# A change to a kernel

A Trainium2 kernel in raw Bass. Each change is traced through the code before it is run; then its result is given, and at the end why.

## The inputs

From the reference program:

~~~python
D_MODEL = 1024
BATCH = 1
SEQ = 1024
DEPTH = 1
CHUNK = 64
Q_BLOCK = 128
EPS = 1e-6
GLA_HEADS = 4
GLA_DK = 64
GLA_DV = 128
GLA_RANK = 16
GLA_TAU = 16.0
SB_HEADS = 8
SB_DH = 64
MEM_LEN = 256
MEM_HEADS = 4
MEM_DH = D_MODEL // MEM_HEADS
PEER_HEADS = 8
PEER_NKEYS = 128
PEER_N = PEER_NKEYS * PEER_NKEYS
PEER_DQ = 256
PEER_TOPK = 16
PEER_TOK_BLOCK = 128
GLA_QK = GLA_HEADS * GLA_DK
GLA_V = GLA_HEADS * GLA_DV
SB_W = SB_HEADS * SB_DH
MIX_W = GLA_V + SB_W
_SPLIT_SIZES = (GLA_QK, GLA_QK, GLA_V, GLA_V, GLA_RANK, SB_W, SB_W, SB_W)
IN_COLS = sum(_SPLIT_SIZES)
kernel_name = "hybrid_gla_stickbreak_peer_block"
_drawn_inputs = setup_inputs
def setup_inputs(seed: int = 0) -> dict:
    key = jax.random.key(seed)
    ks = jax.random.split(key, 24)
    nrm = jax.random.normal
    f32 = jnp.float32
    L, D = DEPTH, D_MODEL
    def gain(k, shape):
        return 1.0 + 0.02 * nrm(k, shape, f32)
    return {
        "x": nrm(ks[0], (BATCH, SEQ, D), f32),
        "mem": nrm(ks[1], (BATCH, MEM_LEN, D), f32),
        "g_mix": gain(ks[2], (L, D)),
        "w_in": nrm(ks[3], (L, D, IN_COLS), f32) * D ** -0.5,
        "w_alpha_up": nrm(ks[4], (L, GLA_RANK, GLA_QK), f32) * GLA_RANK ** -0.5,
        "b_alpha": 0.1 * nrm(ks[5], (L, GLA_QK), f32),
        "g_gla_out": gain(ks[6], (L, GLA_DV)),
        "w_out": nrm(ks[7], (L, MIX_W, D), f32) * MIX_W ** -0.5,
        "g_mem_q": gain(ks[8], (L, D)),
        "g_mem_kv": gain(ks[9], (L, D)),
        "w_mq": nrm(ks[10], (L, D, D), f32) * D ** -0.5,
        "w_mkv": nrm(ks[11], (L, D, 2 * D), f32) * D ** -0.5,
        "w_mo": nrm(ks[12], (L, D, D), f32) * D ** -0.5,
        "g_ffn": gain(ks[13], (L, D)),
        "w_pq": nrm(ks[14], (L, D, PEER_HEADS * PEER_DQ), f32) * D ** -0.5,
        "sub_keys": nrm(ks[15], (L, PEER_HEADS, 2, PEER_NKEYS, PEER_DQ // 2), f32) * (PEER_DQ // 2) ** -0.5,
        "peer_u": nrm(ks[16], (L, PEER_N, D), f32) * D ** -0.5,
        "peer_v": nrm(ks[17], (L, PEER_N, D), f32) * (PEER_HEADS * PEER_TOPK) ** -0.5,
        "g_final": gain(ks[18], (D,)),
    }
def setup_inputs(seed=0):
    import zlib
    import numpy as np
    out = dict(_drawn_inputs(seed))
    spreads = {}
    factors = {'g_mix': 2.894,
     'b_alpha': 3.241,
     'g_gla_out': 6.735,
     'g_mem_q': 8.0,
     'g_mem_kv': 8.0,
     'g_ffn': 64.0,
     'g_final': 8.446}
    for name, (base, spread) in spreads.items():
        noise = np.random.default_rng([zlib.crc32(name.encode()), seed]).standard_normal(out[name].shape)
        drawn = base * np.exp(spread * noise) if base else spread * noise
        out[name] = __import__('jax').numpy.asarray(drawn.astype(out[name].dtype))
    for name, factor in factors.items():
        out[name] = (out[name] * factor).astype(out[name].dtype)
    return out
~~~

## The kernel

This version passes the check below. Parts that the changes do not touch are left out, as marked.

~~~python
from contextlib import ExitStack
import concourse.bass as bass
from concourse import mybir
F32 = mybir.dt.float32
F32R = mybir.dt.float32r
U32 = mybir.dt.uint32
ALU = mybir.AluOpType
ACT = mybir.ActivationFunctionType
AX = mybir.AxisListType.X
ds = bass.ds
P = 128
SEQ = 1024
# ... lines 13 to 18 left out
CHUNK = 64
# ... lines 20 to 24 left out
PH, NKEYS, TOPK = 8, 128, 16
# ... lines 26 to 42 left out
class Core:
# ... lines 44 to 50 left out
    def sem(self, name):
        self.phase_sems.append(self.nc.alloc_semaphore(name=name))
# ... lines 53 to 112 left out
    for _ in range(2):
# ... lines 114 to 117 left out
def norm_phase(co, name, tok, nb, gain, place, rstd, loads=(), sums=None):
# ... lines 119 to 126 left out
    S = 2
    with ExitStack() as cx:
# ... lines 129 to 145 left out
        def _(act):
# ... lines 147 to 156 left out
            def scale(b, s):
                act.wait_ge(turned, b + 1)
                nc.scalar.activation(xs[:, s, :], tok(b), ACT.Copy,
                                     scale=rstd[:, ds(b, 1)]).then_inc(scaled, 1)
# ... lines 161 to 168 left out
        def _(dve):
# ... lines 170 to 182 left out
            def take(b, s):
                dve.wait_ge(turned, b + (1 + S))
                dve.wait_ge(parted, b + 1)
                nc.vector.tensor_tensor(full[:, s, :, :], pt[s][:, :, :], gain(b).unsqueeze(2).broadcast_to([P, KT, P]),
                                        ALU.mult).then_inc(gained, 1)
# ... lines 188 to 204 left out
class Weights:
    def __init__(self, co, name, ctx, n, per, piece, raw_slots=4, U=4, side=None, split_slots=2, raw=None, later=False):
        self.co, self.n, self.per, self.piece, self.R, self.U = co, n, per, piece, raw_slots, U
        sem = lambda what: co.nc.alloc_semaphore(name=f"{name}_{what}")
        self.landed = [sem(f"landed{j}") for j in range(raw_slots)]
# ... lines 210 to 212 left out
        self.name, self.fetched, self.pre = name, False, 0
# ... lines 214 to 223 left out
    def load(self, sp, m, r):
        sp.dma_start(self.raw[:, r, :], self.piece(m)).then_inc(self.landed[r], 16)
# ... lines 226 to 229 left out
    def loads(self, sp, others=None):
        U, R, n = self.U, self.R, self.n
# ... lines 232 to 243 left out
    def highs(self, act, n, j):
        act.wait_ge(self.landed[j % self.R], self.turn(n, j))
        if n >= self.V:
            act.wait_ge(self.used, self.per * (n + 3 - self.V))
        high(self.co.nc, self.hi[:, j % self.V, :], self.raw[:, j % self.R, :]).then_inc(self.hi_ready, 1)
    def turn(self, n, j):
        return (n - j) * (16 // self.R) + 16 * (j // self.R + 1)
    def lows(self, dve, n, j):
        dve.wait_ge(self.hi_ready, n + 1)
        low(self.co.nc, self.lo[:, j % self.V, :], self.raw[:, j % self.R, :], self.hi[:, j % self.V, :]).then_inc(self.ready, 1)
# ... lines 254 to 261 left out
    n_tiles, U = w.n, w.U
# ... lines 263 to 305 left out
def token_gemm_phase(co, name, x, nb, w, evac, loads=(), squares=None):
# ... lines 307 to 309 left out
    U = w.U
# ... lines 311 to 373 left out
def normed_values_phase(co, xv, piece, gain, place, x, rstd, xs, w_raw, heads):
# ... lines 375 to 378 left out
    S, BANKS = 2, 4
# ... lines 380 to 388 left out
    with ExitStack() as cx:
# ... lines 390 to 400 left out
        def _(sp):
            def tokens(p):
                sp.dma_start(co.H[:, pair(p), :], xv[:, pair(p), :]).then_inc(x_landed[p], 16)
            def weight(j):
                sp.dma_start(w_raw[:, j, :], piece(j)).then_inc(w_landed[j], 16)
# ... lines 406 to 414 left out
        def _(act):
# ... lines 416 to 428 left out
            def scale(b):
# ... lines 430 to 432 left out
                nc.scalar.activation(xs[:, b % S, :], tok(b), ACT.Copy, scale=rstd[:, b:b + 1]).then_inc(scaled, 1)
# ... lines 434 to 456 left out
        def _(dve):
# ... lines 458 to 472 left out
            def take(b):
                if b >= S:
                    dve.wait_ge(lo_ready, b - S + 1)
                dve.wait_ge(turned, b + 1)
                nc.vector.tensor_tensor(full[:, b % S, :, :], pt[b % S][:, :, :],
                                        gain.unsqueeze(2).broadcast_to([P, KT, P]), ALU.mult).then_inc(gained, 1)
# ... lines 479 to 546 left out
class BlocksNorm:
    def __init__(self, co, name, cx, tok, nb, gain, place, sums, rstd, S, per, xs=None, full=None):
        self.co, self.tok, self.nb, self.gain, self.place, self.S = co, tok, nb, gain, place, S
# ... lines 550 to 591 left out
    def take(self, dve, b):
        if b >= self.S:
            dve.wait_ge(self.lo_ready, b - self.S + 1)
        dve.wait_ge(self.turned, b + 1)
        self.co.nc.vector.tensor_tensor(self.full[:, b % self.S, :, :], self.pt[b % self.S][:, :, :],
                                        self.gain.unsqueeze(2).broadcast_to([P, KT, P]), ALU.mult).then_inc(self.gained, 1)
# ... lines 598 to 608 left out
    U = w.U
# ... lines 610 to 694 left out
def memory_keys_phase(co, x, w, out, tok, sums, gain, place, rstd, xs, full):
# ... lines 696 to 698 left out
    U, nb, FIRST = w.U, NB // 2, 3
# ... lines 700 to 753 left out
def memory_out_phase(co, parts, nb, w, add, sums, gain, rstd, xs, full):
# ... lines 755 to 758 left out
    U = w.U
# ... lines 760 to 762 left out
    with ExitStack() as cx:
# ... lines 764 to 775 left out
        def _(pe):
            def piece(b, n):
# ... lines 778 to 786 left out
            for n in range(U):
                pe.wait_ge(w.ready, n + 1)
                for b in range(nb):
                    piece(b, n).then_inc(piece_done, 1)
# ... lines 791 to 801 left out
        def _(act):
            act.preload_act_table_set(LN_EXP)
            link = Chain(act, squared)
            for n in range(w.pre, w.n):
                w.highs(act, n, n % U)
            for b in range(nb):
                act.wait_ge(bank_free, nb + b + 1)
                link(nc.scalar.activation(junk[:, :], tok(b), ACT.Square, accum_out=sums[:, b:b + 1]))
# ... lines 810 to 816 stand in the diff
            def empty(c, b):
                dve.wait_ge(piece_done, 2 * nb + U * nb + (b + 1 if c else b + 1 - nb))
                add(c, b, banks[b]).then_inc(bank_free, 1)
            for n in range(w.pre, w.n - 1):
                w.lows(dve, n, n % U)
            empty(0, 0)
            w.lows(dve, w.n - 1, (w.n - 1) % U)
            for b in range(1, nb):
                empty(0, b)
            for b in range(nb):
# ... lines 827 to 830 left out
                norm.variance(dve, b)
                norm.take(dve, b)
# ... lines 833 to 839 stand in the diff
    nc = co.nc
    sem = lambda n: co.sem(f"glafeat_{n}")
    w.begin()
    bank_full, bank_free = w.used, sem("bank_free")
    loaded, split, rank_full, rank_ready, gate_full, gate_ready, log_ready, reset_ready, done, act_done = (
        sem(n) for n in ("loaded", "split", "rank_full", "rank_ready", "gate_full", "gate_ready", "log_ready",
                         "reset_ready", "done", "act_done"))
    U = w.U
    blank = sem("blank")
    with ExitStack() as cx:
# ... lines 850 to 881 left out
        def _(pe):
# ... lines 883 to 892 left out
            def gates(p):
                if p:
                    pe.wait_ge(gate_ready, p)
# ... lines 896 to 903 left out
            pe.wait_ge(split, 2)
# ... lines 905 to 918 left out
        def _(act):
            act.preload_act_table_set(LN_EXP)
            link = Chain(act, act_done)
            def logs(p):
                mag = decay[:, p, :]
                act.wait_ge(gate_ready, p + 1)
# ... lines 925 to 931 left out
            high(nc, wr[:, :, 0:RANK], wa3).then_inc(split, 1)
            w.highs(act, 1, 1)
            for h in range(2):
                act.wait_ge(rank_full, h + 1)
                nc.scalar.activation(rank_t[:, h * HALF:(h + 1) * HALF], pr[0:WIDE, h * HALF:(h + 1) * HALF],
                                     ACT.Copy).then_inc(rank_ready, 1)
# ... lines 938 to 943 left out
        def _(dve):
# ... lines 945 to 949 left out
            def add(p):
                dve.wait_ge(gate_full, p + 1)
                nc.vector.tensor_scalar(gate[:, p, :], pg[:, :], ba[:, p:p + 1], None, ALU.add).then_inc(gate_ready, 1)
# ... lines 953 to 960 left out
            dve.wait_ge(split, 1)
            low(nc, wr[:, :, LOW:WIDE], wa3, wr[:, :, 0:RANK]).then_inc(split, 1)
# ... lines 963 to 975 left out
def gla_phase(co, feat, tok, decay, act_t, w, out):
    nc = co.nc
    sem = lambda n: co.sem(f"gla_{n}")
    args, exps, operands, values = sem("args"), sem("exps"), sem("operands"), sem("values")
    scores, turned, turned_sb, masked = sem("scores"), sem("turned"), sem("turned_sb"), sem("masked")
# ... lines 981 to 986 left out
    with ExitStack() as cx:
# ... lines 988 to 997 left out
        at = co.sb("gla_at", [P, 2, GLA_HEADS, P], ctx=cx)
        vb = co.sb("gla_vb", [P, 2, HALF], ctx=cx)
        state = co.sb("gla_state", [P, 2, 2, GLA_DV], ctx=cx)
        mask = co.sb("gla_mask", [P, 2, CHUNK], ctx=cx)
# ... lines 1002 to 1015 left out
        def _(pool):
# ... lines 1017 to 1019 left out
            pool.memset(mask[:, :, :], 1.0).then_inc(consts, 1)
            pool.wait_ge(consts, 2)
            pool.affine_select(out=mask[:, :, :], in_=mask[:, :, :], compare_op=ALU.is_ge, fill=0.0, base=0,
                               pattern=[[CHUNK, 2], [1, CHUNK]], channel_multiplier=-1).then_inc(consts, 1)
            def value(b, s):
                pool.tensor_copy(vb[:, s, :], tok[:, T_VG, ds(b, 1), :].rearrange("p o c -> p (o c)")).then_inc(values, 1)
# ... lines 1026 to 1032 left out
        def _(dve):
# ... lines 1034 to 1038 left out
            def operand(b, s):
# ... lines 1040 to 1057 left out
                dve.wait_ge(exps, 4 * b + 2)
# ... lines 1059 to 1062 left out
                dve.wait_ge(exps, 4 * b + 3)
# ... lines 1064 to 1067 left out
                dve.wait_ge(exps, 4 * b + 4)
# ... lines 1069 to 1075 left out
            def attend(b, s):
                link.restart()
                dve.wait_ge(scores, b + 1)
# ... lines 1079 to 1099 left out
        def _(act):
            def operand(b, s):
# ... lines 1102 to 1104 left out
                nc.scalar.activation(eq[:, :, :], eq[:, :, :], ACT.Exp, scale=1 / TAU).then_inc(exps, 1)
                nc.scalar.activation(ei[:, :, :], blk(decay, b), ACT.Exp, scale=1 / TAU).then_inc(exps, 1)
                act.wait_ge(args, 3 * b + 2)
                ekf = ek[:, :, :, :, :].rearrange("p a c u s -> p (a c u s)")
                nc.scalar.activation(ekf, ekf, ACT.Exp, scale=1 / TAU).then_inc(exps, 1)
# ... lines 1110 to 1113 left out
                nc.scalar.activation(ed[:, :, :], ed[:, :, :], ACT.Exp, scale=1 / TAU).then_inc(exps, 1)
            def attend(b, s):
                act.wait_ge(turned, b + 1)
                nc.scalar.activation(kt[:, s, :], pk[:, :], ACT.Copy).then_inc(turned_sb, 1)
                act.wait_ge(o_full, b + 1)
                ov = tok[:, T_VG, ds(b, 1), :].rearrange("p o (a h e) -> p (o a) h e", a=2, h=2)
                for h in range(2):
                    nc.scalar.activation(ov[:, :, h, :], po[h][:, :, :], ACT.Copy).then_inc(o_free, 1)
# ... lines 1122 to 1124 left out
        def _(pe):
# ... lines 1126 to 1135 left out
            for b in range(NB):
# ... lines 1137 to 1148 left out
                last.then_inc(scores, 1)
# ... lines 1150 to 1183 left out
def mixer_tokens_phase(co, x, w, heads, tok, sq, ms, small, gain, g_gla, mix_t, mix_b):
# ... lines 1185 to 1188 left out
    var_ready, guess_ready, gate_ready, done, act_done, loaded = (
        sem(n) for n in ("var_ready", "guess_ready", "gate_ready", "done", "act_done", "loaded"))
    gated, turned, hi_ready, lo_ready, values_full, values_taken = (
        sem(n) for n in ("gated", "turned", "hi_ready", "lo_ready", "values_full", "values_taken"))
    U = w.U
    S = NB // 2
    _, var, tmp, rstd = (small[:, j, :] for j in range(4))
    gate = tok[:, T_OG - 1, :, :]
    with ExitStack() as cx:
# ... lines 1198 to 1208 left out
        def _(pe):
            def piece(bank, b, j):
# ... lines 1211 to 1234 left out
            for j in range(U):
                pe.wait_ge(w.ready, j + 1)
                for b in range(NB):
                    piece(banks[b][:, :], b, j).then_inc(piece_done, 1)
# ... lines 1239 to 1244 left out
        def _(act):
# ... lines 1246 to 1253 left out
            for b in range(NB):
                act.wait_ge(bank_free, NB + b + 1)
                nc.scalar.activation(gate[:, b, :], gate[:, b, :], ACT.Silu).then_inc(gate_ready, 1)
# ... lines 1257 to 1263 left out
        def _(dve):
# ... lines 1265 to 1269 left out
            def take(b):
                dve.wait_ge(values_full, b + 1)
                nc.vector.tensor_copy(tok[:, T_VS - 1, b, :], banks[b % S][:, :]).then_inc(values_taken, 1)
            def gates(b):
                dve.wait_ge(gate_ready, b + 1)
# ... lines 1275 to 1304 left out
def stick_phase(co, feat, tok, spare, mix_t, negtri, negone, park, vcol):
# ... lines 1306 to 1315 left out
    S = 6
# ... lines 1317 to 1325 left out
    before = [max([n for n in range(m) if same(n, m)], default=None) for m in range(N)]
# ... lines 1327 to 1330 left out
    with ExitStack() as cx:
# ... lines 1332 to 1359 left out
        def _(pool):
            co.clear_stale(pool)
            pool.memset(zero[:, :], 0.0).then_inc(zeroed, 1)
            def strict(ap, c0, done):
                pool.affine_select(out=ap[:, c0:c0 + P], in_=ap[:, c0:c0 + P], compare_op=ALU.is_gt, fill=0.0,
                                   base=0, pattern=[[1, P]], channel_multiplier=-1).then_inc(done, 1)
# ... lines 1366 to 1375 left out
        def _(act):
            link = Chain(act, act_done)
            act.preload_act_table_set(LN_EXP)
            def queries(pr):
                nc.scalar.activation(feat[:, pr, 0:HALF], feat[:, pr, 0:HALF], ACT.Copy, scale=SB_DH ** -0.5).then_inc(q_ready, 1)
# ... lines 1381 to 1481 left out
def memory_attention_phase(co, q_t, nb, k_t, v, place):
# ... lines 1483 to 1489 left out
    with ExitStack() as cx:
# ... lines 1491 to 1504 left out
        def _(act):
            def exps(b, s):
                act.wait_ge(max_ready, b + 1)
                for h in range(MEM_HEADS):
                    nc.scalar.activation(pr[:, s, h, :], ps[s][:, h, :], ACT.Exp, bias=stat[:, s, 1, h:h + 1],
                                         scale=scale, accum_out=stat[:, s, 2, h:h + 1]).then_inc(probs, 1)
            def body(b, s, more):
                act.wait_ge(turned, b + 1)
                nc.scalar.activation(prt[:, :, :], pt[:, :, :], ACT.Copy).then_inc(turned_sb, 1)
# ... lines 1514 to 1585 left out
class Choice:
    Q = 4
    LOWEST = -3.0e38
    SIGNALS = ("s_ready", "best_ready", "exp_ready", "index_ready", "gate_ready")
# ... lines 1590 to 1592 left out
        self.s_in = sb("s_in", [P, 2, 2, NKEYS])
# ... lines 1594 to 1610 left out
    def exps(self, act, g, q, best_ready, exp_ready):
        act.wait_ge(best_ready, g + 1)
        self.nc.scalar.activation(self.best[:, q, :], self.best[:, q, :], ACT.Exp, bias=self.small[:, 0, q:q + 1],
                                  accum_out=self.small[:, 1, q:q + 1]).then_inc(exp_ready, 1)
    def select(self, dve, put, have, g, q, i2, s_ready, best_ready, exp_ready, index_ready, gate_ready):
        nc = self.nc
        S = [self.s_in[:, i2, c, :] for c in range(2)]
        R = [self.s_rest[:, c, :] for c in range(2)]
        lo, hi = slice(0, 8), slice(8, 16)
        dve.wait_ge(s_ready, g + 1)
# ... lines 1621 to 1656 left out
        dve.sem_inc(best_ready, 1)
# ... lines 1658 to 1681 left out
        dve.sem_inc(index_ready, 1)
        dve.wait_ge(exp_ready, g + 1)
        n = put(nc.vector.reciprocal(self.small[:, 2, q:q + 1], self.small[:, 1, q:q + 1]))
        have(n)
        nc.vector.tensor_scalar(self.gate[:, q, :], self.best[:, q, :], self.small[:, 2, q:q + 1], None, ALU.mult)\
            .then_inc(gate_ready, 1)
        yield
class Ring:
    ROWS = 8
    EARLY = 4
    def __init__(self, co, ctx):
        self.co = co
        self.landed = [co.nc.alloc_semaphore(name=f"row_landed{j}") for j in range(self.ROWS)]
        early = co.sb("early_rows", [P, self.EARLY, 2 * D], ctx=ctx, side="right")
        self.rows = [early[:, j, :] for j in range(self.EARLY)]
    def complete(self, ctx):
        self.co.phase_sems += self.landed
        late = self.co.sb("rows", [P, self.ROWS - self.EARLY, 2 * D], ctx=ctx)
        self.rows += [late[:, j, :] for j in range(self.ROWS - self.EARLY)]
    def gather(self, pool, R, index, uv):
        pool.indirect_dma_start(
            out=self.rows[R % self.ROWS], out_offset=None, in_=uv,
            in_offset=bass.IndirectOffsetOnAxis(ap=index, axis=0),
            bounds_check=NKEYS * NKEYS - 1, oob_is_err=False).then_inc(self.landed[R % self.ROWS], 16)
# ... lines 1706 to 1712 stand in the diff
    w.begin()
    U = w.U
    q_full = w.used
    keys_landed, q_sb, s_full, s_taken = (sem(n) for n in ("keys_landed", "q_sb", "s_full", "s_taken"))
    s_ready, best_ready, exp_ready, index_ready, gate_ready = (sem(n) for n in Choice.SIGNALS)
    iota_ready, done, gain_landed = sem("iota_ready"), sem("done"), sem("gain_landed")
    S = 2
    FIRST = 2
    xh, xl = act_t
    with ExitStack() as cx:
        sk = co.sb("keys_sk", [P, NT, P], ctx=cx)
        qt = co.sb("keys_qt", [P, S, HALF], ctx=cx)
        pq = [cx.enter_context(nc.psum_tensor(f"keys_pq{j}", [P, HALF], F32)) for j in range(S)]
        pss = [cx.enter_context(nc.psum_tensor(f"keys_ps{j}", [P, HB, P], F32)) for j in range(S)]
        block = cx.enter_context(nc.Block())
        @block.gpsimd
        def _(pool):
            co.clear_stale(pool)
            pool.iota(choice.iota[:, :], pattern=[[1, TOPK]], base=0, channel_multiplier=0,
                      allow_small_or_imprecise_dtypes=True).then_inc(iota_ready, 1)
# ... lines 1733 to 1735 left out
            pool.wait_ge(index_ready, 1)
# ... lines 1737 to 1739 left out
        def _(sp):
            def more():
                sp.dma_start(sk[:, :, :], sub_keys[:, 0:NT, :]).then_inc(keys_landed, 16)
# ... lines 1743 to 1747 left out
        def _(pe):
            pe.sem_inc(s_full, S)
            pe.sem_inc(q_full, S)
            def project(n, j):
                pe.wait_ge(w.ready, n + 1)
                pe.wait_ge(q_sb, n + 1)
                for k in range(KT):
                    last = product(nc, pq[j % S][:, :], w.operand(j, slice(k * P, (k + 1) * P)),
                                   (xh[:, k, :], xl[:, k, :]), k == 0, k == KT - 1)
                last.then_inc(q_full, 1)
            def products(n, j):
                pe.wait_ge(keys_landed, 16)
                pe.wait_ge(q_sb, n + (1 + S))
                pe.wait_ge(s_taken, n + 1)
                for b in range(HB):
# ... lines 1763 to 1804 stand in the diff
                count[0] += 1
                ins.then_inc(done, 1)
# ... lines 1807 to 1829 stand in the diff
    MIX = STICK + FAST * (TURNS - SLOW - 1) + 15
    GEMM = 44
# ... lines 1832 to 1840 left out
    def __init__(self):
# ... lines 1842 to 1846 left out
        for x, R in enumerate(rows):
            self.unit.setdefault(R, []).append((x // 4, x % 4))
        for e, at in enumerate((self.MIX, self.OUT)):
            for c in range(2):
                for b in range(4):
                    self.add.setdefault(at + third[32 * c + 28 + b] + 2, []).append((2 * e + c, b))
        self.kept = {self.QUERY + third[8 * m + 7] + 3: m for m in range(KT)}
        turns = [(self.HEAD + self.STEP * u if u < self.SLOW else self.STICK + self.FAST * (u - self.SLOW), u)
# ... lines 1855 to 1864 stand in the diff
        self.exps = {at + 5: u for at, u in units}
        self.probs = {at + 7: u for at, u in units}
# ... lines 1867 to 1870 left out
        norms = [(e, at) for e, at in enumerate((self.QNORM, self.FNORM))]
# ... lines 1872 to 1882 left out
def expert_phase(co, choice, ring, scores, rstd, uv, gf, g_final, out, k_t, v_m, z_b, mix_b, w_out, w_mq, w_mo, w_pq,
# ... lines 1884 to 1888 left out
    HB = NB // 2
    Q = 4
    AHEAD = 2
# ... lines 1892 to 1895 left out
    (gains_landed, s_ready, best_ready, exp_ready, index_ready, gate_ready, dots, row_scaled, row_used,
     acc_kept, acc_turned, var_ready, guess_ready, out_ready, stored, done, act_done) = (
        sem(n) for n in ("gains_landed", "s_ready", "best_ready", "exp_ready", "index_ready", "gate_ready",
                         "dots", "row_scaled", "row_used", "acc_kept", "acc_turned", "var_ready", "guess_ready",
                         "out_ready", "stored", "done", "act_done"))
    at = Later()
# ... lines 1902 to 1910 left out
    (z_full, tanh_ready, halved, scanned, p_turned, p_kept, o_full, o_taken, x_landed, mask_ready) = (
        sem(n) for n in ("z_full", "tanh_ready", "halved", "scanned", "p_turned", "p_kept", "o_full", "o_taken", "x_landed",
                         "mask_ready"))
# ... lines 1914 to 1919 left out
    ak_landed = [sem(f"ak_landed{j}") for j in range(3)]
    a_used, a_copied, a_scored, a_kept, kv_landed = (sem(n) for n in ("a_used", "a_copied", "a_scored", "a_kept", "kv_landed"))
    _, park_q, park_w, park_kv = park
    q_b = o_b = mix_b
    with ExitStack() as cx:
# ... lines 1925 to 1929 left out
        s_in, best, index, gate, small = choice.s_in, choice.best, choice.index, choice.gate, choice.small
# ... lines 1931 to 1934 left out
        accs = [cx.enter_context(nc.psum_tensor(f"expert_acc{j}", [P, D], F32)) for j in range(2)]
# ... lines 1936 to 1939 left out
        sk = sb("sk", [P, 3, P])
        qt = sb("qt", [P, 2, HALF])
# ... lines 1942 to 1949 left out
        above = sb("above", [P, P])
# ... lines 1951 to 1954 left out
        a_bank = [accs[1][:, j * HALF:(j + 1) * HALF] for j in range(2)]
# ... lines 1956 to 1985 left out
        def _(sp):
            sp.sem_inc(stored, 16)
            def store(b):
                sp.wait_ge(out_ready, b + 1)
                sp.dma_start(out[ds(b, 1)].rearrange("o p d -> p (o d)"), hb[:, :]).then_inc(stored, 16)
            def fetch(i):
                src, n = ((w_out, i), (w_mq, i - at.Q0), (w_mo, i - at.O0), (w_pq, i - at.K0))[min(3, i // at.Q0)]
                piece = src[ds(n // 2, 1)].rearrange("o p c -> p (o c)")
                if src is w_pq and n % 2 == 0:
                    if n // 2 >= 3:
                        sp.wait_ge(side_full, n // 2 - 2)
                    sp.dma_start(sk[:, n // 2 % 3, :], sub_keys[:, n // 2, :]).then_inc(sk_landed[n // 2 % 3], 16)
                slot = i % at.SLOTS
                sp.dma_start(w_raw[:, slot, :], piece[:, n % 2 * HALF:(n % 2 + 1) * HALF]).then_inc(w_landed[slot], 16)
# ... lines 2000 to 2003 left out
            def head_piece(i):
                m, half = divmod(i, 2)
# ... lines 2006 to 2013 stand in the diff
            head_piece(1)
            head_piece(2)
# ... lines 2016 to 2030 stand in the diff
            pair_query(3)
            pair_values(3)
# ... lines 2033 to 2049 left out
                sp.wait_ge(out_ready, NB + half)
                sp.dma_start(out[NB - 1:NB].rearrange("o p d -> p (o d)")[:, cols], hb[:, cols]).then_inc(stored, 16)
            sp.wait_ge(stored, 16 * (NB + 1) + 16)
# ... lines 2053 to 2062 stand in the diff
                    R = TOPK * g + r
                    if R < ring.EARLY:
                        continue
# ... lines 2066 to 2071 stand in the diff
            over_blocks(pool, body)
        @block.vector
        def _(dve):
            count = [0]
            def put(ins):
                count[0] += 1
                ins.then_inc(done, 1)
                return count[0]
            def have(n):
                dve.wait_ge(done, n)
            def restart():
                have(count[0])
# ... lines 2084 to 2115 left out
            def finish(b, acc):
# ... lines 2117 to 2130 left out
                for _ in range(2):
# ... lines 2132 to 2135 left out
                    yield
# ... lines 2137 to 2140 left out
                    yield
                nc.vector.scalar_tensor_tensor(hb[:, :], acc[:, :], y, gl[:, :], ALU.mult, ALU.mult).then_inc(out_ready, 1)
                yield
            def later(R):
# ... lines 2145 to 2151 stand in the diff
                    u = at.halve[R]
                    _, _, _, ended = turn(u)
# ... lines 2154 to 2216 left out
                if R in at.gain:
# ... lines 2218 to 2223 left out
                    else:
                        dve.wait_ge(s_ready, PH)
# ... lines 2226 to 2231 left out
                if R in at.keep:
# ... lines 2233 to 2236 left out
                    else:
                        dve.wait_ge(s_ready, PH * (n // 4))
                    kept = late_scores(n // 4)[:, HB * (n % 4):HB * (n % 4 + 1), :]
                    nc.vector.tensor_copy(kept, side[2 + n % 2].rearrange("p (b c) -> p b c", c=NKEYS)).then_inc(side_kept, 1)
            def body(b, odd, more, last):
# ... lines 2242 to 2249 left out
                for h in range(PH):
                    g = PH * b + h
                    restart()
                    chosen = None
                    if not (last and h >= PH - AHEAD):
                        chosen = choice.select(dve, put, have, g + AHEAD, (h + AHEAD) % Q, h % 2, s_ready, best_ready, exp_ready,
                                               index_ready, gate_ready)
                    ended = None
                    for r in range(TOPK):
# ... lines 2259 to 2265 left out
                        if chosen:
                            next(chosen)
                        if more and h == 0:
                            if r == 1:
                                ended = finish(b - 1, accs[1 - odd])
                            elif r > 1:
                                next(ended, None)
            for chosen in (best_ready, index_ready, gate_ready):
                dve.sem_inc(chosen, AHEAD)
            over_blocks(dve, body)
            finish_last(accs[1])
        @block.scalar
        def _(act):
# ... lines 2279 to 2286 stand in the diff
                    dst = dst.rearrange("p c n -> p (c n)")
                nc.scalar.activation(dst, group_scores(g), ACT.Copy).then_inc(s_ready, 1)
# ... lines 2289 to 2296 left out
            def later(R):
                if R in at.a_query:
                    m = at.a_query[R]
                    act.wait_ge(a_used, 2 * m + 2)
                    if m >= 2:
                        act.wait_ge(a_scored, m - 1)
                    nc.scalar.activation(qt[:, m % 2, :], a_bank[m % 2], ACT.Copy).then_inc(a_copied, 1)
# ... lines 2304 to 2311 left out
                if R in at.flipped:
# ... lines 2313 to 2317 left out
                    nc.scalar.activation(probs_t[:, 0:ended], flip_ps[:, 0:ended], ACT.Copy).then_inc(p_kept, 1)
                if R in at.kept:
                    m = at.kept[R]
                    wait_used(act, at.Q0 + 2 * m + 1)
                    nc.scalar.activation(q_b[:, m, :], side[m % 2], ACT.Copy).then_inc(q_kept, 1)
# ... lines 2323 to 2331 left out
                if R in at.turned:
# ... lines 2333 to 2336 left out
                    nc.scalar.activation(m_prt[:, u % 2, :, :], m_pt[u % 2], ACT.Copy).then_inc(m_turned_sb, 1)
# ... lines 2338 to 2350 left out
                if R in at.scale:
# ... lines 2352 to 2355 left out
                    nc.scalar.activation(scaled(e, b), co.H[:, HB + b, :], ACT.Copy, scale=rstd[:, HB + b:HB + b + 1])\
                        .then_inc(b_scaled, 1)
                if R in at.query:
# ... lines 2359 to 2362 left out
                    nc.scalar.activation(qt[:, n % 2, :], side[n % 2], ACT.Copy).then_inc(q_ready, 1)
            def body(b, odd, more, last):
                for h in range(PH):
                    g, q, s = PH * b + h, h % Q, h % 2
# ... lines 2367 to 2373 stand in the diff
                            choice.exps(act, g + AHEAD, (h + AHEAD) % Q, best_ready, exp_ready)
                        if r == 4 and h == 0 and more:
# ... lines 2376 to 2381 left out
                        link(nc.scalar.activation(wt[:, s, 1, r:r + 1], wt[:, s, 0, r:r + 1], ACT.Copy,
# ... lines 2383 to 2387 left out
                        nc.scalar.activation(v, v, ACT.Copy, scale=wt[:, s, 1, r:r + 1]).then_inc(row_scaled, 1)
                        later(R)
                        if R == NB * BLOCK - LAST:
                            act.wait_ge(row_used, R)
                            act.wait_ge(stored, 16 * NB)
                            nc.scalar.activation(acc_sb[:, :, :], accs[odd][:, :].rearrange("p (k t) -> p k t", t=P),
                                                 ACT.Copy).then_inc(acc_kept, 1)
            act.sem_inc(s_ready, AHEAD)
            act.sem_inc(exp_ready, AHEAD)
# ... lines 2397 to 2405 left out
        def _(pe):
            def unit(i, j):
# ... lines 2408 to 2433 left out
                x = z_b[:, k, :] if i >= at.K0 else y_b[half][:, j, :]
                last = nc.tensor.matmul(side[n % 2], w_raw[:, slot, j * P:(j + 1) * P], x, start=k == 0, stop=k == KT - 1)
# ... lines 2436 to 2443 stand in the diff
                    if k == 0 and m >= 2:
                        pe.wait_ge(a_kept, m - 1)
                    last = nc.tensor.matmul(a_bank[m % 2], a_raw[i % 4][:, j * P:(j + 1) * P], z_b[:, k, :],
                                            start=k == 0, stop=k == KT - 1)
                    if j == 3:
                        last.then_inc(a_used, 1)
                if R in at.a_score:
                    m = at.a_score[R]
                    pe.wait_ge(ak_landed[m % 3], 16 * (m // 3 + 1))
# ... lines 2453 to 2456 left out
                    last.then_inc(a_scored, 1)
                if R in at.z:
                    u = at.z[R]
                    pr, feats, b, ended = turn(u)
                    if u == 0:
                        pe.wait_ge(mask_ready, 2)
# ... lines 2463 to 2538 left out
                if R in at.score:
# ... lines 2540 to 2546 left out
                    for b in range(HB):
                        last = nc.tensor.matmul(side[2 + n % 2][:, b * P:(b + 1) * P], qt[:, n % 2, b * P:(b + 1) * P],
                                                sk[:, n % 3, :], start=True, stop=True)
# ... lines 2550 to 2554 left out
                                            stop=k % 4 == 3, is_transpose=True, skip_group_check=True)
                last.then_inc(acc_turned, 1)
# ... lines 2557 to 2563 stand in the diff
                    pe.wait_ge(mo_added, 4 * HB)
                for k in range(KT):
                    nc.tensor.matmul(acc[:, k * P:(k + 1) * P], co.H[:, b, k * P:(k + 1) * P], co.ident[:, :],
# ... lines 2567 to 2581 left out
def program(nc, a, out):
    with ExitStack() as ctx:
# ... lines 2584 to 2591 left out
        def halves(name, width, cx):
# ... lines 2593 to 2604 left out
        prep = ctx.enter_context(nc.semaphore("prep"))
        gl = ctx.enter_context(nc.semaphore("gl"))
        with nc.Block() as block:
            @block.gpsimd
            def _(pool):
# ... lines 2610 to 2613 left out
                pool.affine_select(out=negtri[:, :], in_=negtri[:, :], compare_op=ALU.is_ge, fill=0.0,
                                   base=0, pattern=[[-1, P]], channel_multiplier=1).then_inc(prep, 1)
                pool.affine_select(out=co.ident[:, :], in_=co.ident[:, :], compare_op=ALU.not_equal, fill=1.0,
                                   base=0, pattern=[[-1, P]], channel_multiplier=1).then_inc(prep, 1)
# ... lines 2618 to 2623 left out
        def pieces(name, n, per, src, cx, **kw):
            return Weights(co, name, cx, n, per, lambda m: src[ds(m, 1)].rearrange("o p c -> p (o c)"), **kw)
# ... lines 2626 to 2630 left out
        with mix:
# ... lines 2632 to 2661 left out
            more = [(m_tok[:, :, :], a['mem'].rearrange("(b p) d -> p b d", p=P))]
            def add(c, b, bank):
                h = co.H[:, b, ds(c * HALF, HALF)]
                return nc.vector.tensor_tensor(h, h, bank[:, :], ALU.add)
            w_out = pieces("out_w", KT, NB // 2, a['w_out'], mix, raw_slots=2)
            m_t = [co.sb(f"m_t_{part}", [P, KT, MEM], F32R, ctx=kv, side="right") for part in ("hi", "lo")]
            w_mk = pieces("mk_w", KT, 1, a['w_mk'], kx, raw_slots=2, side="right").ahead()
            mixer_out_phase(co, by_tokens(x_t), NB // 2, w_out, add, loads[0:2] + more, lambda b: co.H[:, b, :], m_tok, sums_q,
                            gains[:, 2, :], by_block(m_t), rstd[:, 0:MB])
        z_b = co.sb("z_b", [P, KT, HALF])
        k_t = z_b[:, 0:4, :].rearrange("p k t -> p (k t)").rearrange("p (k m) -> p k m", m=MEM)
# ... lines 2673 to 2679 stand in the diff
                    w_mv = pieces("mv_w", KT, MB, a['w_mv'], kv, raw_slots=2,
                                  raw=q_a[:, 4:8, :].rearrange("p (r a) t -> p r (a t)", r=2)).ahead()
# ... lines 2682 to 2686 left out
                    w_mq = pieces("mq_w", KT, 1, a['w_mq'], kv, raw_slots=2).ahead()
                    token_gemm_phase(co, "memv", by_tokens(m_t), MB, w_mv,
                                     lambda c, b, bank: nc.vector.tensor_copy(v_m[:, b, ds(c * HALF, HALF)], bank[:, :]))
                    feature_gemm_phase(co, "memq", by_half(HALF, y_t), HALF, w_mq, lambda n, h: q_a[:, ds(n, 1), :])
# ... lines 2691 to 2697 left out
            scores = co.sb("scores", [P, NB // 2, 2 * PH, NKEYS], side="right")
            choice = Choice(co, ctx)
            ring = Ring(co, ctx)
# ... lines 2701 to 2735 left out
        "w_pq": column_tiles(i["w_pq"][0], P),
# ... lines 2737 to 2749 left out
~~~

## The check

Each version is built for the chip and then run in the instruction-level simulator with its race detector on. The run must end, and the outputs must be finite and agree with the reference within bounds. A version can fail by a data race, a semaphore race, a deadlock, NaN or inf, wrong values, a read of memory that it has not written, or a refusal by the build. The simulator fills memory that was never written with NaN and refuses most reads of bytes that still belong to an earlier tile.

## Change 1, to the kernel above

~~~diff
--- before.py
+++ after.py
@@ -810,7 +810,7 @@
                 act.sem_inc(summed, 1)
                 norm.guess(act, b)
                 norm.high(act, b)
-                if b == nb - 2:
+                if b == nb - 3:
                     co.high_of_next(act)
         @block.vector
         def _(dve):
@@ -833,7 +833,7 @@
                 if b == nb - 1:
                     norm.refine(dve, b)
                 norm.low(dve, b)
-                if b == nb - 2:
+                if b == nb - 3:
                     co.low_of_next(dve)
     co.end_phase()
 def gla_features_phase(co, act_t, w, feat, w_alr, w_up, b_alpha, decay):
@@ -1706,7 +1706,7 @@
 def key_scores_phase(co, act_t, rstd, w, sub_keys, scores, choice, ring, uv, gf, g_ffn, z, park_kv):
     nc = co.nc
     sem = lambda n: co.sem(f"keys_{n}")
-    NT = PH
+    NT = w.n
     HB = HALF // P
     kv_parked = sem("kv_parked")
     z_ready = sem("z_ready")
@@ -1763,42 +1763,46 @@
                     last = nc.tensor.matmul(pss[j % S][:, b, :], qt[:, j % S, b * P:(b + 1) * P],
                                             sk[:, ds(n, 1), :].rearrange("p o c -> p (o c)"), start=True, stop=True)
                 last.then_inc(s_full, 1)
-            project(0, 0)
-            for n in range(NT):
-                if n + 1 < NT:
-                    project(n + 1, (n + 1) % U)
-                products(n, n % U)
-        def two_ahead(split, take, beside):
-            for n in range(w.pre, 2):
-                split(n, n)
-            for n in range(NT):
-                if n + 2 < NT:
-                    split(n + 2, (n + 2) % U)
-                take(n, n % U)
-                beside(n)
+            for n in range(0, NT, U):
+                for j in range(U):
+                    project(n + j, j)
+                for j in range(U):
+                    products(n + j, j)
         @block.scalar
         def _(act):
             act.sem_inc(q_sb, S)
-            def take(n, j):
+            def split(n):
+                if w.pre <= n < NT:
+                    w.highs(act, n, n % U)
+            def take(n):
                 act.wait_ge(q_full, n + (1 + S))
                 act.wait_ge(s_full, n + 1)
-                nc.scalar.activation(qt[:, j % S, :], pq[j % S][:, :], ACT.Copy).then_inc(q_sb, 1)
-            def beside(n):
-                for g in range(FIRST):
-                    if n == 2 + g:
-                        act.wait_ge(s_taken, S + 2 * g + 2)
-                        nc.scalar.activation(choice.s_in[:, g, :, :].rearrange("p c n -> p (c n)"),
-                                             scores[:, 0, 2 * g:2 * g + 2, :].rearrange("p c n -> p (c n)"),
-                                             ACT.Copy).then_inc(s_ready, 1)
-                    if n == 4 + 2 * g:
-                        choice.exps(act, g, g, best_ready, exp_ready)
-            two_ahead(lambda n, j: w.highs(act, n, j), take, beside)
+                nc.scalar.activation(qt[:, n % S, :], pq[n % S][:, :], ACT.Copy).then_inc(q_sb, 1)
+            def scores_in(g):
+                act.wait_ge(s_taken, S + 2 * g + 2)
+                nc.scalar.activation(choice.s_in[:, g, :, :].rearrange("p c n -> p (c n)"),
+                                     scores[:, 0, 2 * g:2 * g + 2, :].rearrange("p c n -> p (c n)"),
+                                     ACT.Copy).then_inc(s_ready, 1)
+            split(0)
+            split(1)
+            for g in range(NT // 2):
+                split(2 * g + 2)
+                take(2 * g)
+                if 0 <= g - 1 < FIRST:
+                    choice.exps(act, g - 1, g - 1, best_ready, exp_ready)
+                take(2 * g + 1)
+                split(2 * g + 3)
+                if g < FIRST:
+                    scores_in(g)
         @block.vector
         def _(dve):
             dve.sem_inc(s_taken, S)
-            def take(n, j):
+            def split(n):
+                if w.pre <= n < NT:
+                    w.lows(dve, n, n % U)
+            def take(n):
                 dve.wait_ge(s_full, n + (1 + S))
-                nc.vector.tensor_tensor(scores[:, 0:HB, ds(n, 1), :].rearrange("p b o c -> p (b o) c"), pss[j % S][:, :, :],
+                nc.vector.tensor_tensor(scores[:, 0:HB, n, :], pss[n % S][:, :, :],
                                         rstd[:, 0:HB].unsqueeze(2).broadcast_to([P, HB, P]), ALU.mult).then_inc(s_taken, 1)
             count = [0]
             def put(ins):
@@ -1807,23 +1811,26 @@
                 return count[0]
             def have(n):
                 dve.wait_ge(done, n)
-            def chosen():
-                dve.wait_ge(iota_ready, 1)
-                for g in range(FIRST):
-                    yield from choice.select(dve, put, have, g, g, g, s_ready, best_ready, exp_ready, index_ready, gate_ready)
-                    have(count[0])
-            portions = chosen()
-            def beside(n):
-                if n >= 2:
-                    for _ in range(8):
-                        next(portions, None)
-            two_ahead(lambda n, j: w.lows(dve, n, j), take, beside)
-            for _ in portions:
-                pass
+            def chosen(g):
+                have(count[0])
+                for _ in choice.select(dve, put, have, g, g, g, s_ready, best_ready, exp_ready, index_ready, gate_ready):
+                    pass
+            split(0)
+            split(1)
+            dve.wait_ge(iota_ready, 1)
+            for g in range(NT // 2):
+                split(2 * g + 2)
+                take(2 * g)
+                take(2 * g + 1)
+                split(2 * g + 3)
+                if g < FIRST:
+                    chosen(g)
     co.end_phase()
 class Later:
     SLOTS = 4
     NORM = 26
+    EARLY = 6
+    LATE = 2 * PH - EARLY
     HEAD, TURNS = 2, 4 * SB_HEADS
     SLOW, STEP, FAST = 8, 8, 5
     STICK = HEAD + SLOW * STEP
@@ -1855,10 +1862,12 @@
                  for u in range(self.TURNS)]
         self.z, self.tanh, self.halve, self.scan, self.flip, self.flipped, self.weigh, self.stick = (
             {at + after: u for at, u in turns} for after in (0, 2, 4, 5, 8, 10, 10, 14))
-        self.a_unit = {self.HEAD + x: (x // 4, x % 4) for x in range(8 * PH)}
-        self.a_query = {self.HEAD + 8 * m + 10: m for m in range(PH)}
-        self.a_score = {self.HEAD + 8 * m + 13: m for m in range(PH)}
-        self.a_keep = {self.HEAD + 8 * m + 16: m for m in range(PH)}
+        halves = [x // 2 for x in range(16)] + [8 + x for x in range(8 * (self.LATE - 2))]
+        self.a_unit = {}
+        for x, R in enumerate(halves):
+            self.a_unit.setdefault(R, []).append((x // 4, x % 4))
+        ends = [halves[8 * m + 7] for m in range(self.LATE)]
+        self.a_query, self.a_score, self.a_keep = ({R + after: m for m, R in enumerate(ends)} for after in (2, 5, 7))
         units = [(self.ATTEND + self.UNIT * u, u) for u in range(NB)]
         self.scores = {at + j: (u, j) for at, u in units for j in range(2)}
         self.maxima = {at + 4: u for at, u in units}
@@ -2006,8 +2015,8 @@
                 if half == 0:
                     if m >= 3:
                         sp.wait_ge(a_scored, m - 2)
-                    sp.dma_start(sk[:, m % 3, :], sub_keys[:, PH + m, :]).then_inc(ak_landed[m % 3], 16)
-                piece = w_pq[PH + m:PH + m + 1].rearrange("o p c -> p (o c)")
+                    sp.dma_start(sk[:, m % 3, :], sub_keys[:, at.EARLY + m, :]).then_inc(ak_landed[m % 3], 16)
+                piece = w_pq[at.EARLY + m:at.EARLY + m + 1].rearrange("o p c -> p (o c)")
                 sp.dma_start(a_raw[i % 4], piece[:, half * HALF:(half + 1) * HALF]).then_inc(a_landed[i % 4], 16)
             head_piece(0)
             pair_query(0)
@@ -2016,15 +2025,15 @@
             head_piece(3)
             pair_values(0)
             pair_query(1)
-            for i in range(4, 2 * PH):
+            for i in range(4, 2 * at.LATE):
                 sp.wait_ge(a_used, i - 3)
                 head_piece(i)
             sp.wait_ge(z_full, 8)
             pair_values(1)
             pair_query(2)
-            sp.wait_ge(a_used, 2 * PH)
+            sp.wait_ge(a_used, 2 * at.LATE)
             sp.dma_start(gl[:, :], g_final.broadcast_to([P, D])).then_inc(gains_landed, 16)
-            sp.wait_ge(a_scored, PH)
+            sp.wait_ge(a_scored, at.LATE)
             pair_values(2)
             sp.dma_start(z_b[:, :, :], park_kv.rearrange("p (k t) -> p k t", t=HALF)).then_inc(kv_landed, 16)
             sp.wait_ge(z_full, 16)
@@ -2053,10 +2062,11 @@
         @block.gpsimd
         def _(pool):
             co.clear_stale(pool)
-            pool.memset(above[:, :], -1.0e30).then_inc(mask_ready, 1)
-            pool.wait_ge(mask_ready, 1)
-            pool.affine_select(out=above[:, :], in_=above[:, :], compare_op=ALU.is_ge, fill=0.0, base=0,
-                               pattern=[[1, P]], channel_multiplier=-1).then_inc(mask_ready, 1)
+            def mask():
+                pool.memset(above[:, :], -1.0e30).then_inc(mask_ready, 1)
+                pool.wait_ge(mask_ready, 1)
+                pool.affine_select(out=above[:, :], in_=above[:, :], compare_op=ALU.is_ge, fill=0.0, base=0,
+                                   pattern=[[1, P]], channel_multiplier=-1).then_inc(mask_ready, 1)
             def group(g, q):
                 pool.wait_ge(index_ready, g + 1)
                 for r in range(TOPK):
@@ -2066,6 +2076,8 @@
                     if R >= ROWS:
                         pool.wait_ge(row_used, R - ROWS + 1)
                     ring.gather(pool, R, index[:, q, r:r + 1], uv)
+                    if R == ring.EARLY + 1:
+                        mask()
             def body(b, odd, more, last):
                 for h in range(PH):
                     group(PH * b + h, h % Q)
@@ -2145,7 +2157,7 @@
                 if R in at.a_keep:
                     m = at.a_keep[R]
                     dve.wait_ge(a_scored, m + 1)
-                    nc.vector.tensor_tensor(scores[:, :, PH + m, :], a_bank[m % 2].rearrange("p (b c) -> p b c", c=NKEYS),
+                    nc.vector.tensor_tensor(scores[:, :, at.EARLY + m, :], a_bank[m % 2].rearrange("p (b c) -> p b c", c=NKEYS),
                                             rstd[:, 0:HB].unsqueeze(2).broadcast_to([P, HB, NKEYS]), ALU.mult)\
                         .then_inc(a_kept, 1)
                 if R in at.halve:
@@ -2279,8 +2291,8 @@
             link = Chain(act, act_done)
             def scores_in(g, s):
                 dst = s_in[:, s, :, :]
-                if PH // 2 <= g < PH:
-                    act.wait_ge(a_kept, 2 * (g - PH // 2 + 1))
+                if at.EARLY // 2 <= g < PH:
+                    act.wait_ge(a_kept, 2 * (g - at.EARLY // 2 + 1))
                 if PH * HB <= g < PH * (HB + 1):
                     act.wait_ge(side_kept, 2 * (g - PH * HB + 1))
                 if g < PH * HB:
@@ -2367,7 +2379,7 @@
                     link.restart()
                     act.wait_ge(gate_ready, g + 1)
                     for r in range(TOPK):
-                        if r == 13 and not (last and h >= PH - AHEAD - 1):
+                        if r == (15 if g + AHEAD + 1 < PH else 13) and not (last and h >= PH - AHEAD - 1):
                             act.wait_ge(index_ready, g + AHEAD)
                             scores_in(g + AHEAD + 1, (h + AHEAD + 1) % 2)
                         if r == 12 and not (last and h >= PH - AHEAD):
@@ -2436,8 +2448,7 @@
                 if j == 3:
                     last.then_inc(w_used, 1)
             def later(R):
-                if R in at.a_unit:
-                    i, j = at.a_unit[R]
+                for i, j in at.a_unit.get(R, ()):
                     m, k = i // 2, 4 * (i % 2) + j
                     if j == 0:
                         pe.wait_ge(a_landed[i % 4], 16 * (i // 4 + 1))
@@ -2557,7 +2568,7 @@
             def body(b, odd, more, last):
                 acc = accs[odd]
                 if b == 1:
-                    pe.wait_ge(a_kept, PH)
+                    pe.wait_ge(a_kept, at.LATE)
                 if b >= 2:
                     pe.wait_ge(out_ready, b - 1)
                 if b == HB:
@@ -2673,7 +2684,7 @@
         v_m = z_b[:, 4:8, :].rearrange("p k t -> p (k t)").rearrange("p (b d) -> p b d", d=D)
         with ExitStack() as mem:
             y_t = halves("y_t", HALF, mem)
-            w_pq = pieces("pq_w", PH, 1, a['w_pq'], mem, raw_slots=2)
+            w_pq = pieces("pq_w", Later.EARLY, 1, a['w_pq'], mem, raw_slots=2, U=2)
             with ExitStack() as cx:
                 q_a = co.sb("q_a", [P, KT, HALF], ctx=cx)
                 with kv:
~~~

### Trace

1. Hunks, in order.
   - `memory_out_phase`: `co.high_of_next` and `co.low_of_next` move from `b == nb - 2` to `b == nb - 3`.
   - `key_scores_phase`: `NT = w.n`, now 6. This touches `sk`, `pq`, `pss`, `qt`, `scores`, `q_sb`, `s_full`, `s_taken`, `w.used` and `w.ready`. The PE, scalar and vector loops go by pairs, and `chosen(g)` runs unsplit.
   - `Later`: `EARLY = 6`, `LATE = 10`, new tables `a_unit`, `a_query`, `a_score`, `a_keep`.
   - SP: `head_piece` indices and counts use EARLY and LATE.
   - Pool: the mask of `above` moves behind the gather of row 5.
   - Vector, scalar, PE: the score index, the `a_kept` waits, the r == 15 slot, and the loop over `a_unit`.
   - `w_pq`: 6 pieces, `U=2`.

2. Moved next-weight splits. With nb = 4 the calls move from b = 2 to b = 1. Each highs call waits for its own landed semaphore and each low for `hi_ready`; both engines move by the same block. The bodies of `high_of_next` and `low_of_next` are left out, so how many pieces they split is not printed. The `w.pre <= n < NT` guards accept any `pre`.

3. Weight indices with U = 2. `turn(n, j)` with R = 2 gives n=0: 16, n=2, j=0: 2*8+16 = 32, n=4: 48; n=5, j=1: 4*8+16 = 48. These are the first, second and third loads of each raw slot. The default `split_slots=2` suggests V = 2, though the assignment of V is left out. Under it `highs(2)` waits for used >= 3, which the two initial increments and project(0) meet. Six pieces divide by U = 2.

4. Keys phase, can it lock?
   - First trip: PE runs project(0), project(1) on `q_sb` >= 1 and 2, given by `act.sem_inc(q_sb, S)`. ACT split(2) needs project(0), then take(0) raises `q_sb` to 3, exps is skipped, take(1) raises it to 4, split(3) needs project(1).
   - PE products(0) and products(1) follow. DVE split(2), take(0), take(1) bring `s_taken` to 4, and split(3) needs ACT's split(3), which is already reachable.
   - ACT scores_in(0) waits `s_taken >= 4`, so it is met; DVE chosen(0) gets `s_ready` and raises `best_ready`.
   - Middle trip, g = 1: ACT split(4) needs project(2), whose `w.ready >= 3` came from DVE split(2) before chosen(0). take(2) goes through, then exps(0), which frees DVE's wait on `exp_ready`. take(3) needs project(3), whose low was written by split(3), also before chosen(0).
   - Last trip, g = 2: take(4) needs low 4, written before chosen(1); exps(1) runs; take(5) needs low 5, likewise written. `0 <= g - 1 < FIRST` holds for g = 1 and 2, so both exps run. No cycle here.

5. Operands in the keys phase. `scores[:, 0:HB, n, :]` is [P, 4, 128], as are `pss[n % S]` and the rstd broadcast; one PSUM input on DVE. The PSUM page's limit of one PSUM tensor input for VectorE is kept. `pss` reuse at product n waits `s_taken >= n + 1`, that is, take(n-2). `qt[n % S]` reuse waits `s_full >= n + 1`, that is, products(n-2). The `have(count[0])` opening chosen(1) orders it after the first selection's counted instructions. This part holds.

6. The new tables, by hand.
   - `halves` is 0,0,1,1,...,7,7 and then 8, 9, ..., 71: 16 + 64 = 80 units, 8 for each of 10 values of m.
   - `ends`: m=0 is halves[7] = 3; m=1 is halves[15] = 7; m=2 is halves[23] = 15; m=9 is 71.
   - `a_query`: 5, 9, 17, ..., 73. `a_score`: 8, 12, 20, ..., 76. `a_keep`: 10, 14, 22, ..., 78.
   - First units of m = 2, 3, 4: x = 16, 24, 32, at R = 8, 16, 24.

7. Does the bank turnover fit? `a_bank[m % 2]` is used by head m for its projection and again for its score. PE guards reuse with `if k == 0 and m >= 2: pe.wait_ge(a_kept, m - 1)`. Trip R = 8 on PE: `at.a_unit.get(8)` gives x = 16, so i = 4, j = 0, m = 2, k = 0. PE therefore waits for `a_kept >= 1`.
   - `a_kept` rises in the vector code at `a_keep`, first at R = 10 with m = 0, after `dve.wait_ge(a_scored, m + 1)`, i.e. a_scored >= 1.
   - `a_scored` rises by `last.then_inc(a_scored, 1)` under `if R in at.a_score:`. For m = 0 that is R = 8, in the same `later(8)`, and the text places it after the `a_unit` loop.
   - So PE waits on `a_kept`, DVE waits on `a_scored`, and the matmul that raises it is queued on PE behind the wait.

8. Could something break that cycle?
   - An initial increment of `a_kept`? Every printed reader counts it from zero: `pe.wait_ge(a_kept, at.LATE)` means all ten kept, and scores_in for g = 3 waits for 2, exactly m = 0 and 1. An increment ahead would make these waits too weak; none is printed.
   - Reordering on PE? The TensorE page says MATMULs start and complete in program order and only LDWEIGHTS is pulled ahead, so the score matmul does not overtake the blocked one.
   - Before the change, m = 2 began at HEAD + 16 = 18, while m = 0 was scored at HEAD + 13 = 15, three rows earlier; the wait was then reachable. Now both sit at 8.
   - Other heads: m = 3 begins at 16 after score 12 of m = 1; m = 4 begins at 24 after score 20 of m = 2. Only m = 0 against m = 2 collides, and one is enough.

9. Is R = 8 reached? Units 0 to 15 need `a_landed` for i = 0 to 3, loaded by `head_piece(0)` to `head_piece(3)`, which have no `a_used` wait. PE's turn 0 at R = 2 waits `mask_ready >= 2`; Pool raises it after the gather of row 5, which needs `index_ready >= 1` from the keys phase and no `row_used`, since 5 < 8. The mask move closes there. PE can come to R = 8, and nothing beyond it.

10. Remaining places. SP indices `at.EARLY + m` reach 15 for m = 9, inside the 16 (`2 * PH`). DVE writes `scores` columns 6 to 15; the keys phase writes 0 to 5. scores_in for g = 3 now falls at r = 15, so R = 15, after the keep of m = 1 at R = 14. The counts agree.

11. Weighing. The keys phase, weight slots and head split hold together on the printed lines. The score of head 0 comes after the first unit of head 2 within one PE row, and that unit waits for a result of the score. This cycle is met on every schedule, early in the expert phase, before any output is stored. The forecast is a deadlock over `a_kept` and `a_scored`.

Verdict before the run: it deadlocks (chance of passing: 4 in 100).

### Result

The version deadlocked.

~~~text
DeadlockException: Deadlock detected!
simulate(): machine quiescent with 22 timeline(s) still parked — deadlock:
  core 0 I-11256: parked on SemWait { wait: SyncWait { sync_type: semaphore, id: 242, ant_name: Some("expert_a_scored"), wait_mode: sem_ge_imm, wait_value: Some(1), wait_reg: None }, receive_overhead_ns: 7 }
  core 0 I-17477: parked on SemWait { wait: SyncWait { sync_type: semaphore, id: 136, ant_name: Some("expert_dots"), wait_mode: sem_ge_imm, wait_value: Some(12), wait_reg: None }, receive_overhead_ns: 8 }
[cut]
~~~

## Trying a fix

Step 7 found this cycle. I-11256, parked on expert_a_scored >= 1, is the vector wait at a_keep R = 10; I-17477 wants expert_dots >= 12, likely row 11. The message is cut. Head 0's score must precede R = 8, so the score offset 5 becomes 4.

~~~diff
--- before.py
+++ after.py
@@ -1868,5 +1868,5 @@
             self.a_unit.setdefault(R, []).append((x // 4, x % 4))
         ends = [halves[8 * m + 7] for m in range(self.LATE)]
-        self.a_query, self.a_score, self.a_keep = ({R + after: m for m, R in enumerate(ends)} for after in (2, 5, 7))
+        self.a_query, self.a_score, self.a_keep = ({R + after: m for m, R in enumerate(ends)} for after in (2, 4, 7))
         units = [(self.ATTEND + self.UNIT * u, u) for u in range(NB)]
         self.scores = {at + j: (u, j) for at, u in units for j in range(2)}
~~~

Head 0 is now scored at R = 7, after its copy at R = 5 and before head 2 starts at R = 8. PE then waits there for the keep at vector row 10, which the failing run already reached. Later heads keep their order: scores at 11, 19, ..., 75, keeps unchanged. The remaining risk is a race or another wait after row 8 that the first deadlock hid, in lines left out. Chance of passing: 86 in 100.

The patched version passed the check.

The run confirms that scoring head 0 at row 7 clears the cycle and that the vector engine can do the keep of row 10 before PE passes its guard in row 8; the patched version was not run on a chip. The bank guard stays, so this cures it. "is the vector wait" is unproven: SP waits for the same count in `head_piece(6)`. So the line of I-11256 alone does not show that the failing run reached vector row 10. The message's printed part does not show PE's wait on `a_kept`; that half of the cycle comes from the code, and the patch bears it out. "must precede R = 8" is too strong: standing above the loop in row 8 would do. Other heads give up one row between copy and score.

## Why change 1 failed

An in-order engine must issue the instruction that starts a release chain before it waits for that release. Here the chain runs from PE's score through the vector engine's keep, and back to PE's guard on `a_bank[0]`. The order of the code decides it, and the TensorE page states that MATMULs start in program order. Before the change the three rows from 15 to 18 protected the guard. A chip would hang too (not run).

The trace in hindsight. The forecast was right. Step 7 decided it: rows 8, 8 and 10 and the two waits for 1 recount correctly. One detail of step 9 is false: the `index_ready` that Pool waits on is not raised by the keys phase. The expert phase allocates its own and raises it with `dve.sem_inc(chosen, AHEAD)`; the wait for 1 is met all the same. Step 8's "Only m = 0 against m = 2 collides" holds. The result settles that no unseen increment of `a_kept` or `a_scored` breaks the cycle. Step 2 on the split calls and step 3 on V rested on left-out lines; the patched version leaves those lines alone and passes.

To carry over. When a schedule table is compressed, compare for each reused bank the row of its last producing instruction with the row where the same engine first waits for its release. If the producing row is the later one, the engine blocks itself; if the two rows are equal, the order of blocks inside that row decides.
